# A change to a kernel

A Trainium2 kernel in raw Bass. Each change is traced through the code before it is run; then its result is given, and at the end why.

## The inputs

From the reference program:

~~~python
D_MODEL = 1024
BATCH = 1
SEQ = 1024
DEPTH = 1
N_META = 16
GRID_W = 64
BRANCH_W = D_MODEL // 2
D_MIX = 3 * BRANCH_W
NORM_EPS = 1e-6
NA_HD = 64
NA_HEADS = BRANCH_W // NA_HD
WIN_R = 8
WIN_C = 16
GLA_HEADS = 4
GLA_DV = BRANCH_W // GLA_HEADS
GLA_DK = GLA_DV // 2
GLA_KW = GLA_HEADS * GLA_DK
GLA_LR = 16
GLA_NORMALIZER = 16.0
GLA_CHUNK = 64
GLA_NORM_EPS = 1e-5
RW_N = 64
RW_HEADS = BRANCH_W // RW_N
RW_W_LORA = 64
RW_A_LORA = 64
RW_V_LORA = 32
RW_GN_EPS = 64e-5
CONV_W = 3
NA_COLS = 4 * BRANCH_W
GLA_COLS = 2 * GLA_KW + 2 * BRANCH_W + 2 * GLA_LR
RW_SHIFT_COLS = 3 * BRANCH_W + 2 * RW_W_LORA + 2 * RW_A_LORA
RW_COLS = RW_SHIFT_COLS + BRANCH_W
P_IN = NA_COLS + GLA_COLS + RW_COLS
_first_inputs = first_inputs
_narrow_inputs = first_inputs
DEPTH_2 = 2
N_MIXERS = 2
HEAD_DIM = 64
N_Q_HEADS = D_MODEL // HEAD_DIM
N_KV_HEADS = N_Q_HEADS // 4
GQA_GROUP = N_Q_HEADS // N_KV_HEADS
WINDOW = 128
BLOCK = 128
ROT_DIM = HEAD_DIM // 4
ROPE_THETA = 500000.0
def setup_inputs(seed=0):
    out = dict(first_inputs(seed))
    for name, value in second_inputs(seed + 1).items():
        if name != "x":
            out[name + "_2"] = value
    return out
def setup_inputs(seed=0):
    import zlib
    import numpy as np
    out = dict(_drawn_inputs(seed))
    spreads = {}
    factors = {'attn_sink_2': 64.0, 'lru_b_rgate_2': 55.421, 'lru_b_igate_2': 33.595}
    for name, (base, spread) in spreads.items():
        noise = np.random.default_rng([zlib.crc32(name.encode()), seed]).standard_normal(out[name].shape)
        drawn = base * np.exp(spread * noise) if base else spread * noise
        out[name] = __import__('jax').numpy.asarray(drawn.astype(out[name].dtype))
    for name, factor in factors.items():
        out[name] = (out[name] * factor).astype(out[name].dtype)
    return out
~~~

## The kernel

This version passes the check below. Parts that the changes do not touch are left out, as marked.

~~~python
from contextlib import ExitStack, contextmanager
import numpy as np
import concourse.bass as bass
from concourse import mybir
F32 = mybir.dt.float32
I32 = mybir.dt.int32
U32 = mybir.dt.uint32
ALU = mybir.AluOpType
ACT = mybir.ActivationFunctionType
AX = mybir.AxisListType
P = 128
D = 1024
KD = D // P
SEQ = 1024
META = 16
# ... lines 16 to 18 left out
COLS = X0 + SEQ
NT = SEQ // P
NC = SEQ // CH
# ... lines 22 to 24 left out
BW = 512
# ... lines 26 to 32 left out
RB = 4
# ... lines 34 to 36 left out
NE, FF, CAP = 16, 1024, 128
# ... lines 38 to 42 left out
        self.sem, self.n = sem, 0
    def up(self, by=1):
        self.n += by
        return self.sem, by
    def now(self):
        return self.sem, self.n
class Core:
    def __init__(self, nc, ctx):
        self.nc, self.phases = nc, 0
        self.constants_done = Tally(ctx.enter_context(nc.semaphore("constants_done")))
        self.first_in = [Tally(ctx.enter_context(nc.semaphore(f"first_in{i}"))) for i in range(2)]
# ... lines 54 to 62 left out
    def sb(self, name, shape, dt=F32):
        return self.own(name, shape, dt)
    def sem(self, name):
        t = Tally(self.ctx.enter_context(self.nc.semaphore(f"{name}_{self.number}")))
        self.tallies.append(t)
        return t
# ... lines 69 to 71 left out
        for first in [n for n in numbers if n - 1 not in numbers]:
# ... lines 73 to 82 left out
        st = Stage(k, sb, ctx)
# ... lines 84 to 86 left out
    gp, done = k.nc.gpsimd, k.constants_done
# ... lines 88 to 95 left out
        gp.affine_select(out=ap, in_=ap, compare_op=ALU.is_ge, fill=0.0, base=base, pattern=[[col, cols]],
                         channel_multiplier=part).then_inc(*done.up())
# ... lines 98 to 110 left out
    k.first = [sb(f"first_block{i}", [P, KD, P], F32) for i in range(2)]
# ... lines 112 to 117 left out
        xt, dump, stat = ([st.sb(f"{n}{u}", [P, w]) for u in range(4)]
                          for n, w in (("x_tile", D), ("squares", D), ("norm_stats", 2)))
        x_in = [st.sem(f"x_in{u}") for u in range(4)]
        eps = st.sb("norm_eps", [P, 1])
        g_in, zeroed, eps_set = st.sem("norm_g_in"), st.sem("hnT_zeroed"), st.sem("eps_set")
        squared, logged, rooted = st.sem("squared"), st.sem("logged"), st.sem("rooted")
        scaled, turned, stored = st.sem("scaled"), st.sem("turned"), st.sem("hnT_stored")
        n = NT + 1
        rows = [P] * NT + [META]
        col = [slice(X0 + t * P, X0 + (t + 1) * P) for t in range(NT)] + [slice(M0, X0)]
        src = [io["x"][0, t * P:(t + 1) * P, :] for t in range(NT)] + [io["meta"]]
# ... lines 129 to 137 left out
        def gpsimd(gp):
            gp.wait_ge(*k.constants_done.now())
            gp.memset(hnT[:, :, 0:M0], 0.0).then_inc(*zeroed.up())
# ... lines 141 to 157 left out
        def vector(ve):
            ve.memset(eps[:, :], 1e-6).then_inc(*eps_set.up())
            ve.wait_ge(g_in.sem, 16)
            for k in range(1, n + 2):
                if k <= n:
                    u, r = (k - 1) % 4, rows[k - 1]
                    ve.wait_ge(rooted.sem, k)
                    ve.tensor_scalar(xt[u][0:r, :], xt[u][0:r, :], stat[u][0:r, 1:2], None,
                                     ALU.mult).then_inc(*scaled.up())
                if k >= 2:
                    u, r = (k - 2) % 4, rows[k - 2]
                    ve.wait_ge(turned.sem, k - 1)
                    for half in range(2):
                        part = ps[2 * u + half][:, 0:512].rearrange("p (b t) -> p b t", b=4)[:, :, 0:r]
                        g = gcol[:, 4 * half:4 * half + 4].unsqueeze(2).broadcast_to([P, 4, r])
                        ve.tensor_tensor(hnT[:, 4 * half:4 * half + 4, col[k - 2]], part, g,
                                         ALU.mult).then_inc(*stored.up())
# ... lines 175 to 190 left out
def project(pe, ps, w, src, spans, banks, out_rows=P):
# ... lines 192 to 206 left out
def attention_branch(k, c, ps, io, hnT, mix, sb):
    nc = k.nc
    with stage(k, sb) as st:
        NP, RING, TILES = BW // P, 4, 16
# ... lines 211 to 222 left out
        ahead, low = [t.now() for t in k.first_in], st.sem("gla_low_cleared")
# ... lines 224 to 234 left out
        stat = [st.sb(f"na_stats{u}", [P, 4, 2]) for u in range(3)]
# ... lines 236 to 240 left out
        w_in = [st.sem(f"na_w_in{i}") for i in range(RING)]
        projected, copied, sig, gated = st.sem("projected"), st.sem("copied"), st.sem("gate_sigmoid"), st.sem("gated")
# ... lines 243 to 255 left out
        at = {}
# ... lines 257 to 274 left out
        def bank(i):
            return ps[2 * (i // 2 % 3) + i % 2]
# ... lines 277 to 624 left out
    keep = st.sb("keep", [P, 2, COLS])
    gp.memset(keep[:, :, :], 1.0).then_inc(*done.up())
    gp.wait_ge(*done.now())
    for d, at in ((0, 0), (1, CH - 1)):
# ... lines 629 to 643 left out
def gla_branch(k, c, ps, io, hnT, mix, sb):
    nc = k.nc
    with stage(k, sb) as st:
        PAIRS, GROUPS = 2, NC // RB
        w3, base = w_blocks(io["w_in"][0]), NA_COLS
        wb = [k.first[1]] + [st.sb(f"w_block{i}", [P, KD, P]) for i in range(1, 3)]
        wv, w_low, ahead = st.sb("w_values", [P, KD, 2 * P]), low_rank(k), k.first_in[0].now()
        gd, up = st.sb("gla_gd", [48, COLS]), st.sb("gla_up", [48, 2 * P])
        upb, ng, eps = st.sb("gla_up_bias", [P, 2, 2]), st.sb("gla_norm", [P, 1]), st.sb("gla_eps", [P, 1])
# ... lines 653 to 658 left out
        S = [st.sb(f"gla_state{d}", [P, NC + 2, P]) for d in range(2)]
# ... lines 660 to 662 left out
        w_in, v_in = [st.sem(f"gla_w_in{i}") for i in range(3)], st.sem("gla_v_in")
        made, emptied = st.sem("made"), [st.sem(f"emptied{b}") for b in range(3)]
        lowered, logged, logsig, summed = (st.sem(n) for n in ("lowered", "logged", "log_sigmoid", "summed"))
# ... lines 666 to 668 left out
        read, o_copied, squared, rooted, sig, gated, scaled, normed = (st.sem(n) for n in (
            "read", "o_copied", "squared", "rooted", "sigmoid", "gated", "scaled", "normed"))
        mix_out = [st.sem(f"mix_out{p}") for p in range(PAIRS)]
        keep = keep_masks(st, nc.gpsimd, g)
# ... lines 673 to 681 left out
        def bank(*name):
            return ps[number[name] % 3]
# ... lines 684 to 745 left out
        def gpsimd(gp):
            gp.wait_ge(*g.now())
            gp.memset(eps[:, :], 1e-5).then_inc(*g.up())
            gp.memset(mask[:, :, :], 1.0).then_inc(*g.up())
            for h in HALF:
                for d, sign in ((0, 1), (1, -1)):
                    gp.wait_ge(*g.now())
                    gp.affine_select(out=mask[h, d, :], in_=mask[h, d, :], compare_op=ALU.is_ge, fill=0.0, base=0,
                                     pattern=[[sign, CH]], channel_multiplier=-sign).then_inc(*g.up())
            for p in range(PAIRS):
                for d in range(2):
                    gp.wait_ge(*g.now())
                    gp.wait_ge(logged.sem, 4 * p + 2 * d + 2)
                    gp.memset(lw[d][:, 0:M0], 0.0).then_inc(*g.up())
# ... lines 760 to 1129 left out
def rwkv_branch(k, c, ps, io, hnT, mix, sb):
    nc = k.nc
    with stage(k, sb) as st:
        PAIRS, GROUPS, FULL = 4, 5, 4
        wb, ahead = k.first + [st.sb("w_block2", [P, KD, P])], [t.now() for t in k.first_in]
# ... lines 1135 to 1144 left out
        S, eps = st.sb("rw_state", [P, 2, CH]), st.sb("rw_eps", [P, 1])
# ... lines 1146 to 1151 left out
        w_in = [st.sem(f"rw_w_in{i}") for i in range(3)]
        projected, copied, mixed_in, ranked, lora, tanhed = (st.sem(n) for n in (
            "projected", "raw_copied", "convolved", "low_rank", "lora", "tanhed"))
        padded, summed, excluded, grown, first_grown, ended, alpha_k, alpha_meta = (st.sem(n) for n in (
            "padded", "summed", "excluded", "grown", "first_grown", "ended", "alpha_k", "alpha_meta"))
        squared, totalled, capped, rooted, keyed, scaled_r, built = (st.sem(n) for n in (
            "squared", "totalled", "capped", "rooted", "keyed", "scaled_r", "kb_ar_built"))
# ... lines 1159 to 1212 left out
        keep = keep_masks(st, nc.gpsimd, g)
# ... lines 1214 to 1270 left out
        def gpsimd(gp):
            for p in range(PAIRS):
                prepare_gpsimd(gp, p)
                for q in range(GROUPS):
                    group_gpsimd(gp, GROUPS * p + q)
# ... lines 1276 to 1618 left out
        def chain_tensor(pe, G, i):
# ... lines 1620 to 1627 left out
            at = (i, L.n - 1 - i)
# ... lines 1629 to 1906 left out
        def convolve(ve, out, blk, raw, copies):
            tap = lambda i: conv[:, i, blk:blk + 1]
            ve.wait_ge(copied.sem, copies)
            ve.tensor_scalar(out[:, s0], raw[:, 1 + M0:1 + COLS], tap(1), None, ALU.mult).then_inc(*mixed_in.up())
            ve.wait_ge(*mixed_in.now())
            ve.scalar_tensor_tensor(out[:, s0], raw[:, M0:COLS], tap(0), out[:, s0], ALU.mult, ALU.add).then_inc(*mixed_in.up())
# ... lines 1913 to 1915 left out
        def sums_vector(ve, p, d):
# ... lines 1917 to 1919 left out
            for ins in chunk_sums(ve, csum, sig_, keep, d):
                ins.then_inc(*summed.up())
# ... lines 1922 to 1951 left out
        def qpd_vector(ve, G):
            L = Lane(G)
            ve.wait_ge(q_made.sem, G + 1)
            for d in range(2):
                ve.tensor_tensor(L.Q[:, d], L.flat(2)[:, d], AR[d][:, L.cols(d), sr], ALU.add).then_inc(*q_ready.up())
# ... lines 1957 to 1968 left out
        def chain_vector(ve, G, i):
# ... lines 1970 to 1974 left out
            at = (i, L.n - 1 - i)
            ve.wait_ge(stepped.sem, FULL * L.F + i + 1)
            ve.wait_ge(ds_ready.sem, 2 * G + 2)
            for d in range(2):
                ve.scalar_tensor_tensor(S[:, d, :], s_bank[:, d, :],
                                        dec[L.p % 2][d][:, L.first[d] + at[d]:L.first[d] + at[d] + 1], L.ds[:, d, at[d], :],
# ... lines 1981 to 2022 left out
        def between_vector(ve, p):
            G, old, new = GROUPS * p - 1, p > 0, p < PAIRS
            if new:
                (excl0, _, excl1, _), raw_z, raw_x, (kx, kk, nrm), tmp = temps(p)
# ... lines 2027 to 2058 left out
            if new:
# ... lines 2060 to 2064 left out
                for j, (col, n) in enumerate(SPANS):
                    ve.wait_ge(totalled.sem, 3 * p + j + 1)
# ... lines 2067 to 2075 left out
            if new:
                convolve(ve, r, p, raw_x, copies_done(p, 1))
                ve.wait_ge(rooted.sem, 2 * p + 2)
# ... lines 2079 to 2105 left out
        def vector(ve):
# ... lines 2107 to 2113 left out
            for p in range(PAIRS):
# ... lines 2115 to 2155 left out
            between_vector(ve, PAIRS)
# ... lines 2157 to 2162 left out
def load_out_project(sp, src, blocks, w, wt, xt, src_in, w_in, taken, beside=lambda t: None):
    wv = w.rearrange("(b p) n -> p b n", p=P)
    def rows(t):
        sp.dma_start(xt[t % 4][:, :, :],
                     src[0:blocks, :, t * P:(t + 1) * P].rearrange("b p t -> p b t")).then_inc(*src_in[t % 4].up(16))
        beside(t)
    rows(0)
    for b in range(0, blocks, 2):
        sp.dma_start(wt[:, b:b + 2, :], wv[:, b:b + 2, :]).then_inc(*w_in[b // 2].up(16))
    for t in range(1, 4):
        rows(t)
    for t in range(4, NT):
        sp.wait_ge(taken.sem, 2 * (t - 3))
        rows(t)
def out_products(pe, ps, blocks, wt, xt, src_in, w_in, used, taken):
    for t in range(NT):
        u = t % 4
        pe.wait_ge(src_in[u].sem, 16 * (t // 4 + 1))
        if t >= 4:
            pe.wait_ge(taken.sem, 2 * (t - 3))
        for b in range(blocks):
            if t == 0 and b % 2 == 0:
                pe.wait_ge(w_in[b // 2].sem, 16)
            for h in range(2):
                m = pe.matmul(ps[2 * u + h][:, :], xt[u][:, b, :], wt[:, b, 512 * h:512 * h + 512], start=b == 0,
                              stop=b == blocks - 1)
        m.then_inc(*used.up())
# ... lines 2190 to 2292 stand in the diff
    turned, even, odd = st.sem("x_turned"), st.sem("x_even_copied"), st.sem("x_odd_copied")
    def part(i):
        return xT[:, 4 * (i % 2):4 * (i % 2) + 4, (i // 2) * P:(i // 2 + 1) * P], \
            ps[i % 8][:, :].rearrange("p (b t) -> p b t", b=4)
    def tensor(pe):
        for i in range(2 * NT):
            t, h = i // 2, i % 2
            if x_in and h == 0:
                pe.wait_ge(*x_in[t].now())
            if i >= 8:
                pe.wait_ge((odd if h else even).sem, i // 2 - 3)
            for b in range(4):
                m = pe.transpose(ps[i % 8][:, b * P:b * P + P], X[:, t, (4 * h + b) * P:(4 * h + b + 1) * P],
                                 c["ident"][:, :])
            m.then_inc(*turned.up())
        pe.wait_ge(even.sem, NT)
        pe.wait_ge(odd.sem, NT)
    def scalar(ac):
        for i in range(0, 2 * NT, 2):
            ac.wait_ge(turned.sem, i + 1)
            ac.activation(*part(i), ACT.Copy).then_inc(*even.up())
    def vector(ve):
        for i in range(1, 2 * NT, 2):
            ve.wait_ge(turned.sem, i + 1)
            ve.tensor_copy(*part(i)).then_inc(*odd.up())
# ... lines 2318 to 2320 left out
def windowed_attention(k, c, ps, io, X, mix, sb):
    nc = k.nc
    with stage(k, sb) as st:
        HQ, HD, PAIRS = 16, 64, 8
        xT = st.sb("xT", [P, KD, SEQ])
        weights = st.sb("a_weights", [P, KD, D])
        flat = weights[:, :, :].rearrange("p k c -> p (k c)")
        wk = flat[:, 0:2048].rearrange("p (k c) -> p k c", k=KD)
        wv = flat[:, 2048:4096].rearrange("p (k c) -> p k c", k=KD)
# ... lines 2330 to 2332 left out
        raw, tmp = (x[:, :, :].rearrange("p k c -> p (k c)") for x in k.first)
        y, ln_g, ln_b = (cos, sin), raw, tmp
        kT, qT = st.sb("ak", [P, 2, SEQ]), st.sb("aq", [P, PAIRS, SEQ])
        vt, oT = st.sb("av", [P, NT, 4 * HD]), xT
        s_sb, pT, stat = ([st.sb(f"a_{n}{u}", shape) for u in range(3)] for n, shape in (
# ... lines 2338 to 2347 left out
        out_made, out_taken, totalled, l_chain, meaned, squared, rooted, shifted, normed, scaled, stored = (st.sem(n) for n in (
            "out_made", "out_taken", "totalled", "ln_chain", "meaned", "squared", "rooted", "shifted", "normed", "scaled", "stored"))
        stored_last = st.sem("stored_last")
        items = [(i % 3, i // PAIRS, i % PAIRS) for i in range(NT * PAIRS)]
# ... lines 2352 to 2374 left out
        def setup_sync(sp):
# ... lines 2376 to 2380 left out
            sp.dma_start(wv, w3[:, :, HQ * HD + 256:HQ * HD + 512]).then_inc(*kv_in[1].up(16))
            wo = io["attn_w_o_2"][0].rearrange("(e h j p) n -> h e p j n", e=2, h=2, p=HD)
            def out_weights(e):
                for h, half in enumerate(HALF):
                    sp.dma_start(weights[half, 4 * e:4 * e + 4, :], wo[h, e]).then_inc(*o_in.up(16))
# ... lines 2386 to 2428 left out
        def turn_tensor(pe, s):
# ... lines 2430 to 2436 left out
            pe.matmul(turn_bank(s)[:, :], rot[:, :], raw[:, side(s)]).then_inc(*turned.up())
        def qkv_tensor(pe):
            for s in range(LATE + 1):
# ... lines 2440 to 2443 left out
                if s == 3:
                    pe.wait_ge(kv_in[1].sem, 16)
                    for t in range(NT):
                        if t >= 2:
                            pe.wait_ge(vtaken.sem, t - 1)
                        for d in range(KD):
                            x = pe.matmul(ps[6 + t % 2][:, 0:256], xT[:, d, t * P:(t + 1) * P], wv[:, d, :], start=d == 0,
                                          stop=d == KD - 1)
                        x.then_inc(*vmade.up())
        def copy_scalar(ac, s):
# ... lines 2454 to 2457 left out
            ac.activation(raw[:, side(s)], main_bank(s)[:, :], ACT.Copy).then_inc(*raw_copied.up())
# ... lines 2459 to 2465 left out
        def cos_vector(ve, s):
            ve.wait_ge(raw_copied.sem, s + 1)
            ve.tensor_tensor(part(ORDER[s]), raw[:, side(s)], cos[:, tokens_of(s)], ALU.mult).then_inc(*cosined.up())
# ... lines 2469 to 2481 left out
        def tensor(pe):
            pe.wait_ge(rotated.sem, LATE)
            pe.wait_ge(vtaken.sem, NT)
            for i in range(STEPS):
                if i in late_turn:
                    turn_tensor(pe, late_turn[i])
                if out_step(i):
# ... lines 2489 to 2492 left out
                    if b0 == 0:
                        pe.wait_ge(o_taken.sem, PAIRS * (t + 1))
                        if t:
                            pe.wait_ge(out_taken.sem, 2 * (t - 1) + half + 1)
                    for b in (b0, b0 + 1):
                        x = pe.matmul(ps[6 + half][:, :], oT[:, b, t * P:(t + 1) * P],
                                      weights[:, b, 512 * half:512 * half + 512], start=b == 0, stop=b == KD - 1)
# ... lines 2500 to 2528 left out
        def scalar(ac):
            ac.preload_act_table_set("natural_log_exp_and_others")
            ac.wait_ge(g.sem, g.n)
            for i in range(STEPS):
# ... lines 2533 to 2538 left out
                if 1 <= i < n + 1:
# ... lines 2540 to 2543 left out
                    for h in range(2):
                        ac.activation(s_sb[u][:, h, 0:w], s_sb[u][:, h, 0:w], ACT.Exp, bias=stat[u][:, 2 + h:3 + h],
                                      accum_out=stat[u][:, 4 + h:5 + h]).then_inc(*exped.up())
# ... lines 2547 to 2553 left out
                if t is not None:
# ... lines 2555 to 2557 left out
                    ac.activation(y[(t + 1) % 2][:, :], y[t % 2][:, :], ACT.Square, bias=lst[:, 3:4],
                                  accum_out=lst[:, 4:5]).then_inc(*squared.up())
                    ac.wait_ge(*squared.now())
                    ac.activation(lst[:, 4:5], lst[:, 4:5], ACT.Ln, bias=lst[:, 7:8], scale=1.0 / D).then_inc(*l_chain.up())
                    ac.wait_ge(*l_chain.now())
                    ac.activation(lst[:, 5:6], lst[:, 4:5], ACT.Exp, scale=-0.5).then_inc(*rooted.up())
# ... lines 2564 to 2568 left out
        def vector(ve):
            ve.wait_ge(g.sem, g.n)
            ve.wait_ge(rotated.sem, LATE)
            for i in range(STEPS):
                if 1 <= i < n + 1:
                    u = items[i - 1][0]
                    ve.wait_ge(exped.sem, 2 * i)
                    ve.reciprocal(stat[u][:, 6:8], stat[u][:, 4:6]).then_inc(*inverted.up())
# ... lines 2577 to 2581 left out
                if i < n:
# ... lines 2583 to 2585 left out
                    for h in range(2):
                        head = 8 * (pair // 4) + 4 * h + pair % 4
                        ve.tensor_tensor_reduce(s_sb[u][:, h, 0:width(qb)], ps[2 * u + h][:, 0:width(qb)],
                                                mask[:, m0:m0 + width(qb)], HD ** -0.5, sink[:, head:head + 1], ALU.add,
                                                ALU.max, stat[u][:, h:h + 1]).then_inc(*chain.up())
# ... lines 2591 to 2596 left out
                if out_step(i) and out_step(i)[2] == 6:
                    t, half, _ = out_step(i)
# ... lines 2599 to 2604 left out
                    ve.scalar_tensor_tensor(y[t % 2][:, s], X[:, t, s], ALPHA, ps[6 + half][:, :], ALU.mult, ALU.add,
                                            accum_out=lst[:, half:half + 1]).then_inc(*out_taken.up())
# ... lines 2607 to 2629 left out
        def gpsimd(gp):
            def set_sink(i):
                u, qb, pair = items[i]
                head = 8 * (pair // 4) + pair % 4
                gp.tensor_copy(s_sb[u][:, :, width(qb):width(qb) + 1],
                               sink[:, head:head + 5:4].unsqueeze(2)).then_inc(*sunk.up())
            gp.wait_ge(small_in.sem, 64)
            gp.wait_ge(g.sem, g.n)
            set_sink(0)
            for i in range(STEPS):
                if i + 1 < n:
                    if i >= 2:
                        gp.wait_ge(p_turned.sem, 2 * (i - 1))
                    set_sink(i + 1)
                t = norm_step(i, 4)
                if t is not None and t < NT - 1:
                    if t == 0:
                        gp.wait_ge(ln_in.sem, 32)
                    gp.wait_ge(scaled.sem, t + 1)
                    gp.tensor_tensor(X[:, t, :], y[t % 2][:, :], ln_b[:, :], ALU.add).then_inc(*stored.up())
# ... lines 2650 to 2659 left out
def lru(k, c, ps, io, X, mix, sb):
    nc = k.nc
    with stage(k, sb) as st:
# ... lines 2663 to 2666 left out
        raw, xc = st.sb("l_raw", [P, 2, SEQ + 3]), st.sb("l_xc", [P, 2, SEQ])
# ... lines 2668 to 2671 left out
        lst, eps = [st.sb(f"ln_stats{i}", [P, 7]) for i in range(2)], st.sb("ln_eps", [P, 1])
# ... lines 2673 to 2678 left out
        w_in, wg_in, wo_in, ln_in = [st.sem(f"l_w_in{i}") for i in range(3)], st.sem("l_wg_in"), st.sem("l_wo_in"), st.sem("ln_in")
        projected, raw_copied, convolved, gated_in, gates = (st.sem(n) for n in (
            "projected", "raw_copied", "convolved", "gates_in", "gates"))
        logged, scaled_in, decayed, tanhed, moved, united, rooted, first, scanned = (st.sem(n) for n in (
# ... lines 2683 to 2685 left out
        out_made, out_taken, totalled, meaned, squared, l_chain, rstd, scaled, stored = (st.sem(n) for n in (
# ... lines 2687 to 2702 left out
        def setup_vector(ve):
            e, s, s2, acc = (x[:, :, :] for x in sm)
# ... lines 2705 to 2728 left out
        def sync(sp):
            def block(m):
                n, kind, x = m // 4, m // 2 % 2, m % 2
                col = n * BLK + x * P + (0 if kind else D)
                if m >= 3:
                    sp.wait_ge(projected.sem, 2 * (m - 2))
                sp.dma_start(wb[m % 3][:, :, :], w3[:, :, col:col + P]).then_inc(*w_in[m % 3].up(16))
# ... lines 2736 to 2861 left out
        def vector(ve):
# ... lines 2863 to 2888 left out
            for n in range(N):
# ... lines 2890 to 2902 left out
                for u, (x, z) in enumerate(lanes):
                    at = 0 if z == 0 else SEQ - 1
# ... lines 2905 to 2916 left out
            for t in range(NT):
# ... lines 2918 to 2922 left out
                for h in range(2):
                    cols = slice(512 * h, 512 * h + 512)
# ... lines 2925 to 2937 left out
        def gpsimd(gp):
            for n in range(N):
                for x in range(2):
                    gp.wait_ge(scanned.sem, 4 * n + 2 * x + 2)
                    gp.tensor_tensor(rr[2 * x][:, :], rr[2 * x][:, :], rr[2 * x + 1][:, :], ALU.add).then_inc(*merged.up())
# ... lines 2943 to 2952 left out
def moe(k, c, ps, io, layer, X, rows, out, sb):
    nc = k.nc
    with stage(k, sb) as st:
# ... lines 2956 to 2960 left out
        raw = [st.sb(f"m_logits{i}", [NE, P]) for i in range(3)]
        affT, top = st.sb("m_aff", [NE, SEQ]), st.sb("m_top", [NE, CAP])
        at, atf = st.sb("m_top_at", [NE, CAP], U32), st.sb("m_top_at_float", [NE, CAP])
        gates, tokens = st.sb("m_gates", [P, NE]), st.sb("m_tokens", [P, NE], I32)
        stat, aff = [st.sb(f"m_st{i}", [P, 6]) for i in range(NT)], st.sb("m_aff_tiles", [P, NT, NE + 1])
# ... lines 2966 to 2984 left out
        mean, squared, varied, rooted, scaled, stored, out_done = (st.sem(n) for n in (
# ... lines 2986 to 2989 left out
        grown, y_out, eps = st.sem("grown"), [st.sem(f"y_rows_out{i}") for i in range(2)], st.sb("ln_eps", [P, 1])
        made, kept, joined, w_summed, x_summed = (st.sem(n) for n in (
            "products", "first_kept", "joined", "weights_summed", "tokens_summed"))
        SEVEN = range(3, NE - 1)
        PRODUCTS = ("11", "s4b22", "s2t2", "s1t1", "s3t3", "12b21", "22t4")
        JOINS = ("u2", "u4", "12", "u3", "22", "11", "21")
        W_SUMS = ("t1_0", "t1_1", "t1_2", "t1_3", "t2_0", "t2_1", "t3_0", "t3_1", "t2_2", "t2_3", "t3_2", "t3_3",
                  "t4_0", "t4_1", "t4_2", "t4_3")
        X_SUMS = ("s1", "s3", "s2", "s4")
        EARLY = 4
        half_rows = KD // 2
        def made_at(e, name):
            return len(PRODUCTS) * (e - SEVEN[0]) + PRODUCTS.index(name) + 1
        def joined_at(e, name):
            return len(JOINS) * (e - SEVEN[0]) + JOINS.index(name) + 1
        def w_summed_at(e, name):
            return len(W_SUMS) * (e - SEVEN[0]) + W_SUMS.index(name) + 1
        def x_summed_at(e, name):
            return len(X_SUMS) * (e - SEVEN[0]) + X_SUMS.index(name) + 1
# ... lines 3009 to 3018 left out
        x_sum = lambda i: chosen[:, 2 * i:2 * i + 2, :].rearrange("p a (b t) -> p (a b) t", t=CH)
        first_bank = lambda e: ps[2 if e % 2 == 0 else 0]
        third_bank = lambda e: ps[0 if e % 2 == 0 else 2]
        first_kept, u2, u3, c22 = junk
# ... lines 3023 to 3026 left out
        t2 = lambda j: X[:, j, :]
        t3 = lambda j: X[:, half_rows + j, :]
# ... lines 3029 to 3062 left out
                sp.wait_ge(made.sem, made_at(e, "s4b22"))
                for i in range(8, 12):
                    load(e + 1, i)
                sp.wait_ge(made.sem, made_at(e, "s1t1"))
# ... lines 3067 to 3149 left out
            def product(bank, tokens_, weights, parts=(0, 4)):
                for j in range(*parts):
                    for half in range(2):
                        m = pe.matmul(bank[tok[half], :], tokens_(j), weights(j)[:, 512 * half:512 * half + 512],
                                      start=j == 0, stop=j == 3)
                return m
            def x_quarter(e, r, down):
                return lambda j: x_blocks(e)[:, half_rows * down + j, tok[r]]
            def summed(i):
                return lambda j: x_sum(i)[:, j, :]
            def weight(e, q):
                return lambda j: quarter(e, q, j)
# ... lines 3162 to 3175 left out
                pe.wait_ge(x_summed.sem, x_summed_at(e, "s4"))
# ... lines 3177 to 3186 left out
                pe.wait_ge(joined.sem, joined_at(e, "u4"))
# ... lines 3188 to 3190 left out
                pe.wait_ge(joined.sem, joined_at(e, "u2"))
# ... lines 3192 to 3419 left out
            ve.tensor_reduce(aff[:, 0, NE:], c["after"][:, :], AX.X, ALU.add).then_inc(*numbered.up())
# ... lines 3421 to 3483 left out
                ve.wait_ge(made.sem, made_at(e, "s2t2"))
# ... lines 3485 to 3492 left out
            def join(e):
                ve.wait_ge(made.sem, made_at(e, "s2t2"))
                ve.wait_ge(kept.sem, e - SEVEN[0] + 1)
                ve.tensor_tensor(u2[:, :], ps[1][:, :], first_kept[:, :], ALU.add).then_inc(*joined.up())
                sum_fourth(e, 0)
                sum_fourth(e, 1)
                ve.wait_ge(made.sem, made_at(e, "s1t1"))
                ve.wait_ge(joined.sem, joined_at(e, "u2"))
                ve.tensor_tensor(c22[:, :], first_bank(e)[:, :], u2[:, :], ALU.add).then_inc(*joined.up())
                ve.wait_ge(joined.sem, joined_at(e, "u4"))
                ve.tensor_tensor(c12, ps[3][:, :], c22[:, :], ALU.add).then_inc(*joined.up())
                sum_fourth(e, 2)
                sum_fourth(e, 3)
                ve.wait_ge(made.sem, made_at(e, "s3t3"))
                ve.tensor_tensor(u3[:, :], third_bank(e)[:, :], u2[:, :], ALU.add).then_inc(*joined.up())
                ve.tensor_tensor(c22[:, :], third_bank(e)[:, :], c22[:, :], ALU.add).then_inc(*joined.up())
                ve.wait_ge(made.sem, made_at(e, "12b21"))
                ve.tensor_tensor(first_kept[:, :], first_bank(e)[:, :], first_kept[:, :],
                                 ALU.add).then_inc(*joined.up())
                ve.wait_ge(joined.sem, joined_at(e, "11"))
                ve.tensor_tensor(c12, c12, first_kept[:, :], ALU.mult).then_inc(*acted.up())
                ve.wait_ge(sig.sem, 2 * e + 1)
                ve.wait_ge(*acted.now())
                ve.tensor_tensor(hid[:, 0:512], hid[:, 0:512], c12, ALU.mult).then_inc(*acted.up())
                ve.wait_ge(made.sem, made_at(e, "22t4"))
                ve.tensor_tensor(c21, u3[:, :], ps[1][:, :], ALU.subtract).then_inc(*joined.up())
                ve.wait_ge(joined.sem, joined_at(e, "21"))
                ve.tensor_tensor(c22[:, :], c22[:, :], c21, ALU.mult).then_inc(*acted.up())
                ve.wait_ge(sig.sem, 2 * e + 2)
                ve.wait_ge(*acted.now())
                ve.tensor_tensor(hid[:, 512:1024], hid[:, 512:1024], c22[:, :], ALU.mult).then_inc(*acted.up())
                if e + 1 in SEVEN:
                    for j in range(4):
                        sum_first(e + 1, j)
                    sum_pairs(e + 1)
# ... lines 3528 to 3649 left out
                    gp.wait_ge(made.sem, made_at(e - 1, "s3t3"))
                gp.tensor_tensor(x_sum(0), a21, a22, ALU.add).then_inc(*x_summed.up())
                gp.tensor_tensor(x_sum(1), a11, a21, ALU.subtract).then_inc(*x_summed.up())
                gp.wait_ge(x_summed.sem, x_summed_at(e, "s1"))
                gp.tensor_tensor(x_sum(2), x_sum(0), a11, ALU.subtract).then_inc(*x_summed.up())
                gp.wait_ge(x_summed.sem, x_summed_at(e, "s2"))
# ... lines 3656 to 3706 left out
        eps_set = st.sem("eps_set")
# ... lines 3708 to 3721 left out
def phase(nc, k):
    @contextmanager
    def held():
        with ExitStack() as ctx:
            k.phases += 1
            yield lambda name, shape, dt, n=k.phases: ctx.enter_context(nc.sbuf_tensor(f"{name}_{n}", shape, dt))
# ... lines 3728 to 3732 left out
        ps = [ctx.enter_context(nc.psum_tensor(f"bank{i}", [P, 512], F32)) for i in range(8)]
# ... lines 3734 to 3783 left out
    io = {name: nc.dram_tensor(f"in_{name}", a.shape, mybir.dt.from_np(a.dtype), kind="ExternalInput").ap()
          for name, a in arrays.items()}
    out = nc.dram_tensor("out", (1, SEQ, D), F32, kind="ExternalOutput").ap()
    mix = nc.dram_tensor("mix", (12, P, SEQ), F32, kind="Internal").ap()
    rows = [nc.dram_tensor(name, (SEQ, D), F32, kind="Internal").ap() for name in ("x_rows", "y_rows")]
    program(nc, io, out, mix, rows)
    return _run(nc, [{f"in_{name}": a for name, a in arrays.items()}], core_ids=[0]).results[0]["out"]
~~~

## The check

Each version is built for the chip and then run in the instruction-level simulator with its race detector on. The run must end, and the outputs must be finite and agree with the reference within bounds. A version can fail by a data race, a semaphore race, a deadlock, NaN or inf, wrong values, a read of memory that it has not written, or a refusal by the build. The simulator fills memory that was never written with NaN and refuses most reads of bytes that still belong to an earlier tile. The race detector takes semaphore waits and drains, with what follows from them, as order. Queue order serves between TensorE's matmuls and transposes, except in the row-tile case below; on another engine it does not order a compute instruction's write after an earlier compute instruction's read, whatever the distance. It also counts as data races, when nothing orders them, two engines on one PSUM bank and 32-partition quadrant, reads included; two matmuls from different row tiles of one tiling mode into one bank and quadrant; and two Pool instructions in which different Q7 cores both read or both write the same 16 partitions, the cores being counted from each operand's start partition. A wait on an engine's compute instruction covers its earlier compute instructions. Most reads of SBUF or PSUM bytes last written under another tensor's name are refused, padding included.

## Change 1, to the kernel above

~~~diff
--- before.py
+++ after.py
@@ -2190,103 +2190,250 @@
 def block_one_out(k, ps, io, mix, X, sb):
     nc = k.nc
     with stage(k, sb) as st:
-        BLOCKS, TOGETHER = 12, 4
-        wt, first = st.sb("out_w", [P, BLOCKS, D]), st.sb("out_first", [P, BLOCKS, TOGETHER * P])
-        xt = [st.sb(f"out_in{i}", [P, BLOCKS, P]) for i in range(2)]
-        y, dump, g, eps = st.sb("h_tile", [P, D]), st.sb("squares", [P, D]), st.sb("final_g", [P, D]), st.sb("rms_eps", [P, 1])
-        xin = [st.sb(f"h_in{i}", [P, D]) for i in range(4)]
-        stat = [st.sb(f"out_stats{i}", [P, 4]) for i in range(2)]
+        BLOCKS, HALF_K, PAIRS = 12, 6, 4
+        wt, first = st.sb("out_w", [P, BLOCKS, D]), st.sb("out_first", [P, BLOCKS, 4 * P])
+        third = st.sb("out_third", [P, BLOCKS, 2 * P])
+        w_sum, x_sum = st.sb("out_w_sums", [P, 3, HALF_K, 512]), st.sb("out_in_sums", [P, 4, HALF_K, P])
+        kept, u4 = [st.sb(f"out_kept{i}", [P, 512]) for i in range(2)], st.sb("out_u4", [P, 512])
+        dump, g, eps = wt[:, 0, :], st.sb("final_g", [P, D]), st.sb("rms_eps", [P, 1])
+        h_rows = [st.sb(f"h_in{i}", [P, D]) for i in range(4)]
+        stat = [st.sb(f"out_stats{i}", [P, 4]) for i in range(NT)]
         w_first, mix_first = (x[:, :, :].rearrange("p k c -> p (k c)") for x in k.first)
         ahead = [t.now() for t in k.first_in]
         wv = io["w_out"][0].rearrange("(b p) n -> p b n", p=P)
-        w_in, mix_in = [st.sem(f"out_w_in{b}") for b in range(BLOCKS)], [st.sem(f"mix_in{b}") for b in range(BLOCKS)]
-        src_in, h_in, g_in = [st.sem(f"out_in{i}") for i in range(2)], [st.sem(f"h_in{i}") for i in range(4)], st.sem("final_g_in")
-        made, added, squared, totalled, logged, rooted, scaled, eps_set = (st.sem(n) for n in (
-            "made", "added", "squared", "totalled", "logged", "rooted", "scaled", "eps_set"))
+        w_in = [[st.sem(f"out_w_in{b}_{h}") for h in range(2)] for b in range(BLOCKS)]
+        mix_in, third_in, fourth_in = [st.sem(f"mix_in{b}") for b in range(BLOCKS)], st.sem("third_in"), st.sem("fourth_in")
+        h_in, g_in = [st.sem(f"h_in{i}") for i in range(4)], st.sem("final_g_in")
+        made, joined, w_summed, x_summed, copied = (st.sem(n) for n in (
+            "products", "joined", "weights_summed", "inputs_summed", "first_kept"))
+        squared, totalled, logged, rooted, scaled, eps_set = (st.sem(n) for n in (
+            "squared", "totalled", "logged", "rooted", "scaled", "eps_set"))
+        REST = ("s4b22", "s1t1", "s2t2", "s3t3", "22t4")
+        PRODUCTS = [(0, "11"), (1, "11"), (0, "12b21"), (1, "12b21")] + [(p, n) for p in range(2) for n in REST] + [
+            (p, n) for p in range(2, PAIRS) for n in ("11", "12b21", *REST)]
+        LATER = ("x12", "u2", "u4", "12", "u3", "22", "x22", "x21", "21")
+        JOINS = [(0, "x11"), (0, "11"), (1, "x11"), (1, "11")] + [(p, n) for p in range(2) for n in LATER] + [
+            (p, n) for p in range(2, PAIRS) for n in ("x11", "11", *LATER)]
+        W_SUMS = [f"{t}_{j}" for t in ("t1", "t2", "t3", "t4") for j in range(HALF_K)]
+        X_SUMS = ("s1", "s2", "s4", "s3")
+        BANK = {0: dict(zip(("11", "12b21", *REST), (0, 2, 4, 5, 6, 7, 2))),
+                1: dict(zip(("11", "12b21", *REST), (1, 3, 3, 4, 0, 5, 6))),
+                2: dict(zip(("11", "12b21", *REST), (7, 2, 1, 3, 0, 4, 5))),
+                3: dict(zip(("11", "12b21", *REST), (6, 2, 1, 7, 3, 0, 4)))}
+        FREED = {(0, "22t4"): (0, "11"), (1, "s4b22"): (1, "11"), (1, "s1t1"): (0, "x12"), (1, "s2t2"): (0, "x11"),
+                 (1, "s3t3"): (0, "u4"), (1, "22t4"): (0, "u2"), (2, "11"): (0, "22"), (2, "12b21"): (0, "21"),
+                 (2, "s4b22"): (1, "x11"), (2, "s1t1"): (1, "x12"), (2, "s2t2"): (1, "u2"), (2, "s3t3"): (1, "u4"),
+                 (2, "22t4"): (1, "22"), (3, "11"): (1, "21"), (3, "12b21"): (2, "11"), (3, "s4b22"): (2, "x12"),
+                 (3, "s1t1"): (2, "x11"), (3, "s2t2"): (2, "u4"), (3, "s3t3"): (2, "u2"), (3, "22t4"): (2, "22")}
+        KEPT = {(1, "s2t2"): 1, (2, "s4b22"): 2, (3, "s1t1"): 3}
+        def made_at(p, name):
+            return PRODUCTS.index((p, name)) + 1
+        def joined_at(p, name):
+            return JOINS.index((p, name)) + 1
+        def w_summed_at(name):
+            return W_SUMS.index(name) + 1
+        def x_summed_at(p, name):
+            return len(X_SUMS) * p + X_SUMS.index(name) + 1
+        bank = lambda p, name: ps[BANK[p][name]]
+        left, right = slice(0, 512), slice(512, 1024)
+        weight = lambda b, cols: w_first[:, cols] if b == 0 else wt[:, b, cols]
+        row_cols = lambda p, r: slice(256 * (p % 3 if p < 2 else 0) + P * r, 256 * (p % 3 if p < 2 else 0) + P * r + P)
+        rows_of = lambda p: third if p == 2 else first
+        block = lambda p, r, down: rows_of(p)[:, HALF_K * down:HALF_K * down + HALF_K, row_cols(p, r)]
         def sync(sp):
             def x_tile(t):
                 if t >= 4:
-                    sp.wait_ge(added.sem, 2 * (t - 3))
-                sp.dma_start(xin[t % 4][:, :], io["x"][0, t * P:(t + 1) * P, :]).then_inc(*h_in[t % 4].up(16))
-            for b in range(1, BLOCKS):
-                sp.dma_start(first[:, b, :], mix[b, :, 0:TOGETHER * P]).then_inc(*mix_in[b].up(16))
+                    sp.wait_ge(scaled.sem, t - 3)
+                sp.dma_start(h_rows[t % 4][:, :], io["x"][0, t * P:(t + 1) * P, :]).then_inc(*h_in[t % 4].up(16))
+            for b in (*range(1, BLOCKS), 0):
+                sp.dma_start(first[:, b, :], mix[b, :, 0:4 * P]).then_inc(*mix_in[b].up(16))
             for t in range(4):
                 x_tile(t)
             sp.dma_start(g[:, :], io["final_norm_g"].partition_broadcast(P)).then_inc(*g_in.up(16))
             for layer in range(2):
                 sp.dma_start(k.router[layer][:, :, :], io["moe_w_router_2"][layer].rearrange(
                     "(k p) e -> p k e", p=P)).then_inc(*k.router_in.up(16))
-            for t in range(TOGETHER, NT):
-                if t >= TOGETHER + 2:
-                    sp.wait_ge(made.sem, 2 * (t - 1))
-                sp.dma_start(xt[t % 2][:, :, :],
-                             mix[0:BLOCKS, :, t * P:(t + 1) * P].rearrange("b p t -> p b t")).then_inc(*src_in[t % 2].up(16))
+            sp.dma_start(third[:, :, :], mix[0:BLOCKS, :, 4 * P:6 * P].rearrange("b p t -> p b t")).then_inc(*third_in.up(16))
+            sp.wait_ge(made.sem, made_at(0, "22t4"))
+            sp.dma_start(first[:, :, 0:2 * P], mix[0:BLOCKS, :, 6 * P:8 * P].rearrange("b p t -> p b t")).then_inc(*fourth_in.up(16))
+            for t in range(4, NT):
                 x_tile(t)
             sp.wait_ge(*k.router_in.now())
         def tensor(pe):
-            def product(t, h, b):
-                at, cols = slice(t * P, (t + 1) * P), slice(512 * h, 512 * h + 512)
-                src = mix_first[:, at] if b == 0 else first[:, b, at] if t < TOGETHER else xt[t % 2][:, b, :]
-                return pe.matmul(ps[2 * (t % 4) + h][:, :], src, wt[:, b, cols] if b else w_first[:, cols], start=b == 0,
-                                 stop=b == BLOCKS - 1)
+            def raw(p, b, right_cols=False):
+                name = "12b21" if b >= HALF_K else "11"
+                src = mix_first[:, row_cols(p, 0)] if b == 0 and p < 2 else rows_of(p)[:, b, row_cols(p, 0)]
+                m = pe.matmul(bank(p, name)[:, :], src, weight(b, left), start=b % HALF_K == 0, stop=b % HALF_K == HALF_K - 1)
+                if b % HALF_K == HALF_K - 1:
+                    m.then_inc(*made.up())
+            def product(p, name, tokens, weights):
+                if (p, name) in FREED:
+                    pe.wait_ge(joined.sem, joined_at(*FREED[p, name]))
+                if (p, name) in KEPT:
+                    pe.wait_ge(copied.sem, KEPT[p, name])
+                for j in range(HALF_K):
+                    m = pe.matmul(bank(p, name)[:, :], tokens[:, j, :], weights(j), start=j == 0, stop=j == HALF_K - 1)
+                m.then_inc(*made.up())
+            def summed(t):
+                return lambda j: w_sum[:, t - 2, j, :]
             for b in range(BLOCKS):
                 if b == 0:
                     pe.wait_ge(*ahead[0])
                     pe.wait_ge(*ahead[1])
                 else:
                     pe.wait_ge(mix_in[b].sem, 16)
-                    pe.wait_ge(w_in[b].sem, 16)
-                for t in range(TOGETHER):
-                    for h in range(2):
-                        m = product(t, h, b)
-                        if b == BLOCKS - 1:
-                            m.then_inc(*made.up())
-            for t in range(TOGETHER, NT):
-                pe.wait_ge(src_in[t % 2].sem, 16 * (t // 2 - 1))
-                for h in range(2):
-                    pe.wait_ge(added.sem, 2 * (t - 4) + h + 1)
-                    for b in range(BLOCKS):
-                        m = product(t, h, b)
-                    m.then_inc(*made.up())
+                    pe.wait_ge(w_in[b][0].sem, 16)
+                for p in range(2):
+                    raw(p, b)
+            for p in range(PAIRS):
+                if p >= 2:
+                    pe.wait_ge((third_in if p == 2 else fourth_in).sem, 16)
+                    product(p, "11", block(p, 0, 0), lambda j: weight(j, left))
+                    product(p, "12b21", block(p, 0, 1), lambda j: weight(HALF_K + j, left))
+                pe.wait_ge(x_summed.sem, x_summed_at(p, "s4"))
+                if p == 0:
+                    for j in range(HALF_K):
+                        pe.wait_ge(w_in[HALF_K + j][1].sem, 16)
+                product(p, "s4b22", x_sum[:, 3], lambda j: weight(HALF_K + j, right))
+                pe.wait_ge(w_summed.sem, w_summed_at("t1_5"))
+                product(p, "s1t1", x_sum[:, 0], lambda j: weight(j, right))
+                pe.wait_ge(w_summed.sem, w_summed_at("t2_5"))
+                product(p, "s2t2", x_sum[:, 1], summed(2))
+                pe.wait_ge(w_summed.sem, w_summed_at("t3_5"))
+                pe.wait_ge(x_summed.sem, x_summed_at(p, "s3"))
+                product(p, "s3t3", x_sum[:, 2], summed(3))
+                pe.wait_ge(w_summed.sem, w_summed_at("t4_5"))
+                product(p, "22t4", block(p, 1, 1), summed(4))
+        def sum_inputs(en, p):
+            a11, a12, a21, a22 = (block(p, r, down) for r in range(2) for down in range(2))
+            if p < 2:
+                for b in range(BLOCKS):
+                    en.wait_ge(mix_in[b].sem, 16)
+            else:
+                en.wait_ge((third_in if p == 2 else fourth_in).sem, 16)
+            if p:
+                en.wait_ge(made.sem, made_at(p - 1, "s1t1"))
+            en.tensor_tensor(x_sum[:, 0], a21, a22, ALU.add).then_inc(*x_summed.up())
+            en.wait_ge(x_summed.sem, x_summed_at(p, "s1"))
+            if p:
+                en.wait_ge(made.sem, made_at(p - 1, "s2t2"))
+            en.tensor_tensor(x_sum[:, 1], x_sum[:, 0], a11, ALU.subtract).then_inc(*x_summed.up())
+            en.wait_ge(x_summed.sem, x_summed_at(p, "s2"))
+            en.tensor_tensor(x_sum[:, 3], a12, x_sum[:, 1], ALU.subtract).then_inc(*x_summed.up())
+            if p:
+                en.wait_ge(made.sem, made_at(p - 1, "s3t3"))
+            en.tensor_tensor(x_sum[:, 2], a11, a21, ALU.subtract).then_inc(*x_summed.up())
         def vector(ve):
-            for t in range(NT):
-                s = stat[t % 2]
-                ve.wait_ge(h_in[t % 4].sem, 16 * (t // 4 + 1))
-                for h in range(2):
-                    c = slice(512 * h, 512 * h + 512)
-                    ve.wait_ge(made.sem, 2 * t + h + 1)
-                    if t:
-                        ve.wait_ge(squared.sem, 2 * t)
-                        ve.wait_ge(scaled.sem, t)
-                    ve.tensor_tensor(y[:, c], ps[2 * (t % 4) + h][:, :], xin[t % 4][:, c], ALU.add).then_inc(*added.up())
+            def sum_weights():
+                for j in range(HALF_K):
+                    if j:
+                        for h in range(2):
+                            ve.wait_ge(w_in[j][h].sem, 16)
+                    else:
+                        ve.wait_ge(*ahead[0])
+                        ve.wait_ge(*ahead[1])
+                    ve.tensor_tensor(weight(j, right), weight(j, right), weight(j, left), ALU.subtract).then_inc(*w_summed.up())
+                for j in range(HALF_K):
+                    ve.wait_ge(w_in[HALF_K + j][1].sem, 16)
+                    ve.wait_ge(w_summed.sem, w_summed_at(f"t1_{j}"))
+                    ve.tensor_tensor(w_sum[:, 0, j, :], weight(HALF_K + j, right), weight(j, right),
+                                     ALU.subtract).then_inc(*w_summed.up())
+                for j in range(HALF_K):
+                    ve.wait_ge(w_summed.sem, w_summed_at(f"t2_{j}"))
+                    ve.tensor_tensor(w_sum[:, 1, j, :], w_sum[:, 0, j, :], weight(j, left), ALU.subtract).then_inc(*w_summed.up())
+                for j in range(HALF_K):
+                    ve.wait_ge(w_in[HALF_K + j][0].sem, 16)
+                    ve.tensor_tensor(w_sum[:, 2, j, :], w_sum[:, 0, j, :], weight(HALF_K + j, left),
+                                     ALU.subtract).then_inc(*w_summed.up())
+            def join(out, a, b, op=ALU.add):
+                ve.tensor_tensor(out, a, b, op).then_inc(*joined.up())
+            def first_joins(p):
+                h = h_rows[2 * p % 4][:, left]
+                ve.wait_ge(h_in[2 * p % 4].sem, 16 * (p // 2 + 1))
+                ve.wait_ge(made.sem, made_at(p, "12b21"))
+                join(h, bank(p, "11")[:, :], h)
+                ve.wait_ge(joined.sem, joined_at(p, "x11"))
+                join(h, bank(p, "12b21")[:, :], h)
+            def finish(t):
+                s = stat[t]
                 ve.wait_ge(squared.sem, 2 * t + 2)
                 ve.tensor_tensor(s[:, 2:3], s[:, 0:1], s[:, 1:2], ALU.add).then_inc(*totalled.up())
                 if t == 0:
                     ve.wait_ge(g_in.sem, 16)
                 ve.wait_ge(rooted.sem, t + 1)
-                ve.scalar_tensor_tensor(X[:, t, :], y[:, :], s[:, 3:4], g[:, :], ALU.mult, ALU.mult).then_inc(*scaled.up())
+                ve.scalar_tensor_tensor(X[:, t, :], h_rows[t % 4][:, :], s[:, 3:4], g[:, :], ALU.mult,
+                                        ALU.mult).then_inc(*scaled.up())
+            def later_joins(p):
+                u, upper, lower = kept[p % 2], h_rows[2 * p % 4], h_rows[(2 * p + 1) % 4]
+                ve.wait_ge(made.sem, made_at(p, "s4b22"))
+                join(upper[:, right], bank(p, "s4b22")[:, :], upper[:, right])
+                ve.wait_ge(copied.sem, p + 1)
+                ve.wait_ge(made.sem, made_at(p, "s2t2"))
+                join(u[:, :], bank(p, "s2t2")[:, :], u[:, :])
+                ve.wait_ge(joined.sem, joined_at(p, "u2"))
+                join(u4[:, :], bank(p, "s1t1")[:, :], u[:, :])
+                ve.wait_ge(joined.sem, joined_at(p, "u4"))
+                join(upper[:, right], upper[:, right], u4[:, :])
+                if p:
+                    finish(2 * p - 1)
+                ve.wait_ge(made.sem, made_at(p, "s3t3"))
+                join(u[:, :], bank(p, "s3t3")[:, :], u[:, :])
+                join(u4[:, :], bank(p, "s3t3")[:, :], u4[:, :])
+                ve.wait_ge(joined.sem, joined_at(p, "22"))
+                ve.wait_ge(h_in[(2 * p + 1) % 4].sem, 16 * (p // 2 + 1))
+                join(lower[:, right], lower[:, right], u4[:, :])
+                join(lower[:, left], lower[:, left], u[:, :])
+                finish(2 * p)
+                ve.wait_ge(made.sem, made_at(p, "22t4"))
+                ve.wait_ge(joined.sem, joined_at(p, "x21"))
+                join(lower[:, left], lower[:, left], bank(p, "22t4")[:, :], ALU.subtract)
+            sum_inputs(ve, 0)
+            sum_weights()
+            first_joins(0)
+            first_joins(1)
+            for p in range(PAIRS):
+                if p >= 2:
+                    first_joins(p)
+                later_joins(p)
+            finish(NT - 1)
         def scalar(ac):
-            ac.preload_act_table_set("natural_log_exp_and_others")
-            for b in range(1, BLOCKS):
-                ac.dma_start(wt[:, b, :], wv[:, b, :]).then_inc(*w_in[b].up(16))
-            ac.wait_ge(eps_set.sem, 1)
-            for t in range(NT):
-                s = stat[t % 2]
-                for h in range(2):
-                    c = slice(512 * h, 512 * h + 512)
-                    ac.wait_ge(added.sem, 2 * t + h + 1)
-                    if t >= 2:
-                        ac.wait_ge(scaled.sem, t - 1)
-                    ac.activation(dump[:, c], y[:, c], ACT.Square, accum_out=s[:, h:h + 1]).then_inc(*squared.up())
+            def keep(p):
+                ac.wait_ge(made.sem, made_at(p, "11"))
+                if p >= 2:
+                    ac.wait_ge(joined.sem, joined_at(p - 2, "x21"))
+                ac.activation(kept[p % 2][:, :], bank(p, "11")[:, :], ACT.Copy).then_inc(*copied.up())
+            def root(t, ready):
+                s = stat[t]
+                for h, name in ready:
+                    ac.wait_ge(joined.sem, joined_at(t // 2, name))
+                    cols = slice(512 * h, 512 * h + 512)
+                    ac.activation(dump[:, cols], h_rows[t % 4][:, cols], ACT.Square, accum_out=s[:, h:h + 1]).then_inc(*squared.up())
                 ac.wait_ge(totalled.sem, t + 1)
                 ac.activation(s[:, 2:3], s[:, 2:3], ACT.Ln, bias=eps[:, :], scale=1.0 / D).then_inc(*logged.up())
                 ac.wait_ge(*logged.now())
                 ac.activation(s[:, 3:4], s[:, 2:3], ACT.Exp, scale=-0.5).then_inc(*rooted.up())
-        nc.gpsimd.memset(eps[:, :], 1e-6).then_inc(*eps_set.up())
+            ac.preload_act_table_set("natural_log_exp_and_others")
+            for rows, h in ((range(1, HALF_K), 0), (range(HALF_K, BLOCKS), 0), (range(HALF_K, BLOCKS), 1), (range(1, HALF_K), 1)):
+                for b in rows:
+                    cols = slice(512 * h, 512 * h + 512)
+                    ac.dma_start(wt[:, b, cols], wv[:, b, cols]).then_inc(*w_in[b][h].up(16))
+            ac.wait_ge(eps_set.sem, 1)
+            keep(0)
+            keep(1)
+            for p in range(PAIRS):
+                if p >= 2:
+                    keep(p)
+                root(2 * p, ((0, "11"), (1, "12")))
+                root(2 * p + 1, ((1, "x22"), (0, "21")))
+        def gpsimd(gp):
+            gp.memset(eps[:, :], 1e-6).then_inc(*eps_set.up())
+            for p in range(1, PAIRS):
+                sum_inputs(gp, p)
+        gpsimd(nc.gpsimd)
         sync(nc.sync)
+        vector(nc.vector)
         tensor(nc.tensor)
         scalar(nc.scalar)
-        vector(nc.vector)
 def mixer_out(k, ps, io, mix, blocks, w, layer, X, sb):
     pass
 def transpose_x(nc, c, ps, X, xT, st, x_in=None):
~~~

### Trace

1. The hunks, in order.
 - Allocation: `xt`, `y`, `xin` and a separate `dump` go. `third`, `w_sum`, `x_sum`, `kept`, `u4`, `h_rows` and eight `stat` come. `dump` becomes `wt[:, 0, :]`.
 - Semaphores: `w_in` splits in halves; `joined`, `w_summed`, `x_summed`, `copied` are new; `added` and `src_in` go.
 - Tables: PRODUCTS, JOINS, BANK, FREED, KEPT.
 - `sync`: `mix_in[0]` is now loaded, `third` and the second filling of `first` are added, and `x_tile` waits on `scaled`.
 - `tensor`: Winograd's seven products per row pair.
 - `sum_inputs`, on VectorE for p=0 and on Pool for p=1..3; `sum_weights`, joins and `finish` on VectorE; `keep` and `root` on ScalarE.

2. Algebra. s1=a21+a22, s2=s1-a11, s4=a12-s2, s3=a11-a21. t1=b12-b11, t2=b22-t1, t3=b22-b12, t4=t2-b21 would be the usual set. The code has `w_sum[:,0]` = b22 - t1 = t2, `w_sum[:,1]` = t2 - b11 and `w_sum[:,2]` = t2 - b21 = t4. Is t2 - b11 right? b22-b12+b11-b11 = b22-b12 = t3. Yes. `summed(2)`, `(3)`, `(4)` index 0, 1, 2. u2 = a11b11 + s2t2; u4 = u2 + s1t1; 12 = u4 + s4b22 + x; u3 = u2 + s3t3; 22 = u4 + s3t3; 21 = u3 - a22t4. This is correct.

3. JOINS order against issue. `first_joins(0)`: x11, 11; `first_joins(1)`: the same. `later_joins`: x12, u2, u4, 12, u3, 22, x22, x21, 21, which is LATER. `finish` increments others. For p=2, 3: x11, 11, then LATER. Counts match.
 PRODUCTS against issue: the raw loop at b=5 increments for p=0 then p=1 "11", at b=11 "12b21" for both. Then REST per p, and for p≥2 11, 12b21, REST: s4b22, s1t1, s2t2, s3t3, 22t4. Matches.

4. W_SUMS: t1_0..5, t2, t3, t4, in VectorE order. t3 waits only on t2_j; `weight(j,left)` was covered by t1's waits. t4 waits on `w_in[6+j][0]`; its `w_sum[:,0]` was waited on through t2_5 in the t3 loop. t1 writes `weight(j,right)` in place; nobody else reads it before t1_5. For b=0 this is `w_first[:, 512:1024]`, loaded by the earlier prefetch, and 1024 columns wide. X_SUMS: s1, s2, s4, s3 in order; index 0, 1, 3, 2. Matches `x_sum[:,3]` for s4 and `[:,2]` for s3.

5. X sums' semaphore has two engines: VectorE for p=0, Pool for p=1. Could Pool's increments run ahead of VectorE's? Pool for p=1 waits `made_at(0,"s1t1")`, product index 5, count 6. That product follows TensorE's wait `x_summed_at(0,"s4")`=3. s3 for p=0 is the fourth increment, and that wait does not make s1t1 wait for s3. PE's s1t1 also waits `w_summed` t1_5, incremented by VectorE after `sum_inputs(ve,0)`. A wait on an engine's compute instruction covers its earlier compute instructions, so s3 is done before t1_5. Closed.

6. x_sum hazards. Pool s1 for p waits s1t1 of p-1, which reads `x_sum[:,0]`. But s4 of p-1 read x_sum[:,0]? No: s2 did, and s4 reads s2; both came before. `x_sum[:,1]` is overwritten after s2t2 of p-1; its other reader, s4 of p-1, was on Pool (waited by the PE's s4 wait). `x_sum[:,3]`'s reader s4b22 precedes s1t1 in TensorE order. `x_sum[:,2]` waits s3t3. All are covered.
 Does Pool raise a core-to-core problem? Every operand starts at partition 0 with 128 partitions, so each core stays on its own 16.

7. Operand shapes. `x_sum[:, 0]` is [P,6,128]; `block` is [P,6,128]. `row_cols(p,r)`: p=0 gives 0/128, p=1 gives 256/384, p=2 and 3 give 0/128 of `third` and of `first`. `mix_first[:, row_cols]` for b=0 serves only p<2 raw. For p≥2 and for the sums, `first[:,0,:]` is read, hence `mix_in[0]`, which `sum_inputs` waits for over all twelve blocks. The PE's 22t4 with `block(p,1,1)` reads blocks 6..11, waited in the raw loop for p<2 and by `third_in` or `fourth_in` for p≥2.

8. Refilling `first[:, :, 0:256]` after `made_at(0,"22t4")`. Readers of those columns: raw p=0, VectorE's sums of p=0, 22t4 of p=0. The VectorE sums precede t4_5, which the PE waited for. Pool's p=1 reads columns 256..511 only. Closed.

9. PSUM, with FREED and KEPT, run by hand. p0: 11→0, 12b21→2, s4b22→4, s1t1→5, s2t2→6, s3t3→7, 22t4→2. p1: 11→1, 12b21→3, s4b22→3, s1t1→4, s2t2→0, s3t3→5, 22t4→6.
 - (0,22t4) bank 2 waits (0,11), the reader of 12b21. Good.
 - (1,s4b22) bank 3 waits (1,11). (1,s1t1) bank 4 waits (0,x12).
 - (1,s2t2) bank 0: readers x11 (waited) and keep(0), copied≥1. Good.
 - (1,s3t3) bank 5: u4 of p0. (1,22t4) bank 6: u2 of p0.
 - (2,11) bank 7: readers u3 and 22 of p0, waits 22. (2,12b21) bank 2: (0,21).
 - (2,s4b22) bank 1: x11 of p1 and copied≥2. (2,s1t1) bank 3: x12 of p1. (2,s2t2) bank 0: u2 of p1. (2,s3t3) bank 4: u4 of p1. (2,22t4) bank 5: 22 of p1.
 - (3,11) bank 6: 21 of p1. (3,12b21) bank 2: (2,11). (3,s4b22) bank 1: s1t1 of p2 is bank 3? BANK[2] zips 11→7, 12b21→2, s4b22→1, s1t1→3, s2t2→0, s3t3→4, 22t4→5. So bank 1 waits x12 of p2: good. (3,s1t1) bank 7: x11 of p2, copied≥3. (3,s2t2) bank 3: u4 of p2. (3,s3t3) bank 0: u2. (3,22t4) bank 4: 22.
 ScalarE `keep` and VectorE x11 both read bank "11", on two engines.

10. Does anything order keep(p) against x11(p)? `keep(0)` waits `made_at(0,"11")`=1 and reads bank 0. `first_joins(0)` waits `made_at(0,"12b21")`=3 and reads bank 0 by `join(h, bank(p, "11")[:, :], h)`. No wait there names `copied`; the first `copied` wait stands in `later_joins`. ScalarE's `keep` does not wait on `joined` for p<2, and for p≥2 only on `joined_at(p-2,"x21")`. For p=0 the order is loose: keep may start after count 1, x11 after count 3.
 Is there an indirect path? VectorE's x11(0) follows `sum_weights`, which waits for `w_in[b][1]` of b=1..11. These DMAs are issued by ScalarE before `keep(0)` in its queue, so they give no order to keep's completion. Count 3 comes from TensorE, whose 12b21 products do not wait on `copied`. So ScalarE's read and VectorE's read of bank 0, same quadrants, are unordered; the check counts reads against reads. The Trainium skill's PSUM page says ScalarE-read with VectorE-read on one bank and quadrant raises PSUM_COLLISION.

11. Same for p=1: keep(1) reads bank 1 after made≥2, x11(1) reads it after made≥4. For p=2: keep(2) waits (0,x21), long past, and made (2,11); x11(2) waits made (2,12b21). TensorE's (2,12b21) waits `(0,"21")` only. ScalarE reaches keep(2) after `root(3)`, which waits `totalled` 4, incremented in `finish(3)` inside `later_joins(2)`; so keep(2) follows x11(2)? `root(3)` waits totalled≥4, from `finish(2*p-1)` with p=2, issued after `copied.sem, p+1`=3.

12. That last step is a cycle to test. VectorE in `later_joins(2)` waits `copied`≥3 before u2. copied 3 is keep(2), issued on ScalarE after root(2) and root(3). root(3) waits `totalled`≥4, which comes from `finish(3)`, issued on VectorE after the u2 and 12 joins of p=2. So VectorE waits for keep(2), ScalarE waits for finish(3). Is the same met earlier? `finish(1)` sits in `later_joins(1)` after copied≥2, which keep(1) gave up front. `finish(3)` exists nowhere else before. In `scalar`, the loop runs `p=1: root(2), root(3)` and then `p=2: keep(2)`; no other `keep(2)`. The cycle is closed: VectorE at `ve.wait_ge(copied.sem, 3)`, ScalarE at `ac.wait_ge(totalled.sem, 4)`.

13. Remaining places, briefly. `dump = wt[:, 0, :]` is never loaded, since b=0 uses `w_first`; it is written only by ScalarE's Square. Space: the total cannot be summed whole, as other allocations are left out.

14. Weighing. The deadlock in step 12 holds on every schedule: copied stops at 2 and totalled at 3. The bank read pair of step 10 is unordered too, but in time x11(0) follows 24 weight subtractions and all weight halves, far after keep(0), which fits a collision detector by order only. The run cannot end either way. The cycle is certain, and a run that cannot end is the forecast; the unordered PSUM reads are the rival.

Verdict before the run: it deadlocks (chance of passing: 3 in 100).

### Result

The version failed with a data race.

~~~text
PsumBankConflict: PSUM bank conflict (core 0): DVE READ(bank0) and the earlier Activation READ(bank0) both use PSUM bank 0, partitions 0-31, and nothing orders them: the earlier instruction is Activation instruction #1054 and engine DVE is only synchronized with Activation instructions through #1031.
Prior Instruction I-17851 : ACT Activation wait:S[products_7]>=1 out=[dt.float32@out_kept0_7_set:[[512, 128], [1, 512]]] in=[dt.float32@bank0_set:[[512, 128], [1, 512]], 0, 1, 0] func=ActivationFunctionType.Copy  update:S[first_kept_7]++1
Current Instruction I-17452 : DVE TensorTensor wait:S[products_7]>=3 out=[dt.float32@h_in0_7_set:[[1024, 128], [1, 512]]] in=[dt.float32@bank0_set:[[512, 128], [1, 512]], dt.float32@h_in0_7_set:[[1024, 128], [1, 512]]] op=AluOpType.add  update:S[joined_7]++1
~~~

## Trying a fix

Step 10: the DVE `x11` read of bank0 (`products_7`>=3) is unordered with ACT `keep(0)`; DVE has synchronized only through #1031, not #1054. `first_joins` needs a `copied` wait. Step 12's cycle needs `keep(p + 1)` before `root(2 * p + 1)`. Join "22" overwrites `u4`, at p=0 still unordered with "12"'s read.

~~~diff
--- before.py
+++ after.py
@@ -2352,4 +2352,5 @@
                 ve.wait_ge(h_in[2 * p % 4].sem, 16 * (p // 2 + 1))
                 ve.wait_ge(made.sem, made_at(p, "12b21"))
+                ve.wait_ge(copied.sem, p + 1)
                 join(h, bank(p, "11")[:, :], h)
                 ve.wait_ge(joined.sem, joined_at(p, "x11"))
@@ -2379,4 +2380,5 @@
                 ve.wait_ge(made.sem, made_at(p, "s3t3"))
                 join(u[:, :], bank(p, "s3t3")[:, :], u[:, :])
+                ve.wait_ge(joined.sem, joined_at(p, "12"))
                 join(u4[:, :], bank(p, "s3t3")[:, :], u4[:, :])
                 ve.wait_ge(joined.sem, joined_at(p, "22"))
@@ -2422,7 +2424,7 @@
             keep(1)
             for p in range(PAIRS):
-                if p >= 2:
-                    keep(p)
                 root(2 * p, ((0, "11"), (1, "12")))
+                if 1 <= p < PAIRS - 1:
+                    keep(p + 1)
                 root(2 * p + 1, ((1, "x22"), (0, "21")))
         def gpsimd(gp):
~~~

Each `x11` now follows its `keep`. `keep(2)` needs only TensorE's (2, "11") and join (0, "x21"), so it runs before `root(3)`; `keep(3)` likewise before `root(5)`. Counts of `copied` stay in order, and no buffer is added. The new `first_joins` wait would lengthen the old cycle but the moved `keep` removes it. Remaining risks are a race hidden behind the first stop and rounding in the seven-product form, which reaches the later routing. Chance of passing: 82 in 100.

The patched version passed the check.

The run confirms the order of the bank reads and the end of the cycle; it was not run on a chip. The patch cures both and gives up overlap of `keep` with `x11`. No run tested alone the `u4` wait or the moved `keep`. The forecast's "`keep(2)` needs only" is false: it also stands behind `root(2)`, whose `totalled` wait needs `finish(2)`. The `copied` wait in `later_joins` is now redundant.

## Why change 1 failed

The deciding rule is in the message and the check: two engines on one PSUM bank and quadrant, reads included, need an order. The Trainium skill's PSUM page says the same of the chip. Before the change only VectorE read these banks.

The cycle's rule is that a wait cannot end when its increment stands in a queue behind a wait that depends on it.

On a chip, overlapping reads raise PSUM_COLLISION and mostly return wrong data. Here x11(0) follows 24 weight subtractions, so whether the two ever overlap is not run.

The trace in hindsight. Step 10 found the reported pair, but step 14 ranked it below the deadlock: "in time x11(0) follows 24 weight subtractions ... which fits a collision detector by order only". That clause names the very detector that the check describes, so the elapsed time excused nothing, and the report did not depend on an overlap. The pair is met at p=0, while `ve.wait_ge(copied.sem, p + 1)` with p=2 blocks only two pairs later.

The cycle of step 12 follows from the code, though no run reached it. The patched version does not have it: `keep(p + 1)` is issued before `root(2 * p + 1)`.

Step 11 broke off at a question: its order of keep(2) after x11(2) holds only through that cycle. The trace did not look at `u4`, which join "22" overwrites after "12" reads it; at p=0 no printed wait between them covers "12", and no message reported it. The counts of steps 3, 4 and 9 recount correctly. Two details were wrong without effect: in step 6, for p=1, s4 of p-1 ran on VectorE and not on Pool, and in step 7 p=2 reads `third[:, 0, :]` and not `first[:, 0, :]`.

To carry over. When a change lets a second engine read or write a PSUM bank and quadrant that another engine uses, look for an order between the two accesses, by a direct wait or a chain of waits; a shared wait on the matmul gives none. Rank an unordered pair at the first trip above a deadlock at a later one.
